# A change to a kernel

A Trainium2 kernel in Tile. Each change is traced through the code before it is run; then its result is given, and at the end why.

## The inputs

From the reference program:

~~~python
D_MODEL = 1024
BATCH = 1
SEQ = 256
DEPTH = 1
PLE_DIM = 256
EPS = 1e-6
SSD_HEADS = 16
SSD_HEAD_DIM = 64
SSD_INNER = SSD_HEADS * SSD_HEAD_DIM
SSD_GROUPS = 2
SSD_STATE = 64
SSD_CONV = 4
SSD_CHUNK = 128
SSD_CONV_CH = SSD_INNER + 2 * SSD_GROUPS * SSD_STATE
ATT_HEADS = 16
ATT_HEAD_DIM = 64
ATT_INNER = ATT_HEADS * ATT_HEAD_DIM
MOBA_BLOCK = 256
MOBA_TOPK = 3
MOBA_QCHUNK = 16
ROPE_THETA = 10000.0
IN_SPLITS = (SSD_INNER, SSD_CONV_CH, SSD_HEADS, ATT_INNER, ATT_INNER, ATT_INNER, D_MODEL, D_MODEL)
IN_WIDTH = 7440
N_GROUPS = 4
EXPERTS_PER_GROUP = 8
TOPK_IN_GROUP = 2
D_EXPERT = 256
CHUNK = 64
HEAD_SIZE = 64
D_RWKV = D_MODEL
N_RWKV_HEADS = D_RWKV // HEAD_SIZE
D_CONV = D_MODEL
CONV_WIDTH = 31
D_DECAY_LORA = 64
D_AAA_LORA = 64
D_GATE_LORA = 128
D_FF = 4 * D_MODEL
N_BRANCHES = 2
RMS_EPS = 1e-6
LN_EPS = 1e-5
GN_EPS = 64e-5
DECAY_OFFSET = 0.5
COL_RKV = 3 * D_RWKV
COL_GLU = 2 * D_CONV
COL_GATE = N_BRANCHES * D_MODEL
_drawn_inputs = setup_inputs
def setup_inputs(seed=0):
    out = dict(first_inputs(seed))
    for name, value in second_inputs(seed + 1).items():
        if name != "x":
            out[name + "_2"] = value
    return out
def setup_inputs(seed=0):
    import zlib
    import numpy as np
    out = dict(_drawn_inputs(seed))
    spreads = {}
    factors = {'b_router_group': 8.0,
     'b_router_expert': 3.037,
     'ple_norm_w': 5.988,
     'b_gate_2': 3.402,
     'aaa_a0_2': 4.016,
     'k_k_2': 47.617,
     'k_a_2': 3.591,
     'ln_x_g_2': 4.08,
     'ln_x_b_2': 8.0,
     'conv_b_2': 4.31,
     'conv_ln_g_2': 3.192,
     'conv_ln_b_2': 8.0,
     'norm_ff_g_2': 3.181}
    for name, (base, spread) in spreads.items():
        noise = np.random.default_rng([zlib.crc32(name.encode()), seed]).standard_normal(out[name].shape)
        drawn = base * np.exp(spread * noise) if base else spread * noise
        out[name] = __import__('jax').numpy.asarray(drawn.astype(out[name].dtype))
    for name, factor in factors.items():
        out[name] = (out[name] * factor).astype(out[name].dtype)
    return out
~~~

## The kernel

This version passes the check below. Parts that the changes do not touch are left out, as marked.

~~~python
from contextlib import ExitStack
import numpy as np
import concourse.bass as bass
import concourse.tile as tile
from concourse import mybir
from concourse._compat import with_exitstack
F32 = mybir.dt.float32
F32R = mybir.dt.float32r
BF = mybir.dt.bfloat16
I32 = mybir.dt.int32
AF = mybir.ActivationFunctionType
ALU = mybir.AluOpType
AX = mybir.AxisListType
T = 256
D = 1024
NEG = -1.0e30
# ... lines 17 to 59 left out
        self.at = {}
        self.n = 0
    def add(self, name, width):
        self.at[name] = (self.n, width)
# ... lines 64 to 70 left out
def pack(i):
# ... lines 72 to 101 left out
    d["w_ff2"] = np.ascontiguousarray(i["w_ff2_2"][0].reshape(8, 2, 2, 128, 2, 512).transpose(0, 4, 1, 3, 2, 5))
    d["w_l1"] = _cut(np.concatenate([i["decay_w1_2"][0], i["aaa_a1_2"][0], i["gate_g1_2"][0]], axis=1), 256)[0]
    d["w_l2"] = np.ascontiguousarray(np.concatenate([i["decay_w2_2"][0], i["aaa_a2_2"][0]], axis=0))
# ... lines 105 to 111 stand in the diff
    coff2, d["const2"] = _lay([(n, c[n]) for n in _CONST2_ORDER])
    cw = i["conv_w"][0]
    pc = [("anw", _col(i["attn_norm_w"][0])), ("snw", _col(i["ssd_norm_w"][0])),
          ("convb", _col(i["conv_b"][0])),
          ("convw", np.concatenate([_col(cw[j]) for j in range(4)], axis=1)),
          ("dskip", _col(np.repeat(i["d_skip"][0], 64))),
          ("alog", _rep(i["a_log"][0])),
          ("dtb", np.concatenate([i["dt_bias"][0].reshape(16, 1), np.zeros((112, 1), np.float32)], axis=0)),
          ("rbias", np.concatenate([_rep(i["b_router_group"][0]), _rep(i["b_router_expert"][0])], axis=1)),
          ("mnw", _col(i["moe_norm_w"][0])), ("plw", _col(i["ple_norm_w"][0])), ("mixw", _col(i["norm_mix_g_2"][0])),
# ... lines 122 to 132 left out
class Net:
    def __init__(self, ctx, tc, a, off, tap=None):
# ... lines 135 to 137 left out
        self.cst = ec(tc.tile_pool(name="cst", bufs=1))
        self.tmp = ec(tc.tile_pool(name="tmp", bufs=2))
        self.ps = ec(tc.tile_pool(name="ps", bufs=4, space=bass.MemoryType.PSUM))
        self.uid = 0
        self.rr = 0
    def pool(self, name, bufs=1, side="left"):
        return self.tc.tile_pool(name=name, bufs=bufs, side=side, reuse_waits="tile")
    def streams(self, name, raw, wsp):
        st = ExitStack()
        self.raw, self.wsp = (st.enter_context(self.pool(name + n, b)) for n, b in (("raw", raw), ("wsp", wsp)))
        return st
    def work(self, name, na8=1, na4=2):
        st = ExitStack()
        self.act = self.sub = st.enter_context(self.pool(name))
        self.na8, self.na4 = na8, na4
        return st
# ... lines 154 to 156 left out
    def name(self, s):
        self.uid += 1
        return f"{s}_{self.uid}"
    def a8(self, dt=F32, shape=(128, 8, 256), s="a"):
        return self.act.tile(list(shape), dt, name=self.name(s), tag="a8", bufs=self.na8)
    def t2(self, shape=(128, 512), dt=F32, s="t", bufs=6):
        return self.tmp.tile(list(shape), dt, name=self.name(s), tag="t2", bufs=bufs)
    def small(self, shape, dt=F32, s="s", bufs=8):
        n = int(np.prod(shape[1:]))
        assert n <= 64
        return self.tmp.tile(list(shape), dt, name=self.name(s), tag="sm", bufs=14)
    def bank(self, shape=(128, 512), tag="A", s="ps", dt=F32):
        return self.ps.tile(list(shape), dt, name=self.name(s), tag=tag, bufs=4)
    def P(self, name, j=0, n=1):
        o, w = self.off["p"][name]
        return self.par[:, o + j:o + j + n]
    def C(self, name):
        for key, t in (("c0", "const0"), ("c", "const"), ("c2", "const2")):
            if name in self.off[key]:
                o, w = self.off[key][name]
                return getattr(self, t)[:, o:o + w]
    def fetch(self, src, shape=(128, 2, 512)):
        r = self.raw.tile(list(shape), F32, name=self.name("raw"), tag="raw")
# ... lines 180 to 183 left out
        hi = self.wsp.tile(list(r.shape), F32R, name=self.name("whi"), tag="whi")
        lo = self.wsp.tile(list(r.shape), F32R, name=self.name("wlo"), tag="wlo")
# ... lines 186 to 188 left out
    def pieces(self, src, n=512):
        for p in range(4):
            yield (2 * p, 2) + self.split(self.fetch(src[p], (128, 2, n)))
    def pin(self, on=True):
# ... lines 193 to 197 left out
    def feat(self, xh, xl, src, n=4, tag="A", pieces=None, pin=lambda i: None):
        nc = self.nc
        out = [self.bank((128, 256), tag) for _ in range(n)]
        for k0, kn, hi, lo in (self.pieces(src, 128 * n) if pieces is None else pieces):
            for f in range(n):
                c = slice(f * 128, f * 128 + 128)
                for k in range(kn):
                    kt = k0 + k
# ... lines 206 to 209 left out
    def toks(self, xh, xl, src, tag="A", pin=lambda i: None):
        out = [self.bank((128, 512), tag) for _ in range(2)]
        for k0, kn, hi, lo in self.pieces(src):
            self.tok_piece(out, xh, xl, k0, k0, kn, hi, lo, 7, pin)
        return out
    def tok_piece(self, out, xh, xl, x0, k0, kn, hi, lo, last, pin=lambda i: None):
        nc = self.nc
        for tt in range(2):
            s = slice(tt * 128, tt * 128 + 128)
            for k in range(kn):
                kt = k0 + k
# ... lines 221 to 224 left out
        V = self.nc.vector
        V.tensor_scalar(r.bitcast(I32), v.bitcast(I32), -0.5, 1597463007.0, op0=ALU.mult, op1=ALU.add)
        for _ in range(3):
# ... lines 228 to 240 left out
        self.rsqrt(ss, r, self.small(tuple(ss.shape), s="sd"))
# ... lines 242 to 249 left out
        nc.vector.tensor_reduce(s2, ss, axis=AX.X, op=ALU.add)
# ... lines 251 to 253 left out
        V = nc.vector
# ... lines 255 to 257 left out
        V.tensor_scalar(k, f, float(np.log2(np.e)), MAGIC, op0=ALU.mult, op1=ALU.add)
        V.tensor_scalar(k, k, MAGIC, None, op0=ALU.subtract)
# ... lines 260 to 266 left out
        V.tensor_scalar(p, f, c[8], None, op0=ALU.mult)
# ... lines 268 to 270 left out
        V.tensor_scalar(e, k, 127.0, 8388608.0, op0=ALU.add, op1=ALU.mult)
        V.scalar_tensor_tensor(out, p, 1.0, e.bitcast(F32), op0=ALU.add, op1=ALU.mult)
    def diag(self, r, n=2):
        out = []
        for tt in range(n):
# ... lines 276 to 279 left out
    def transpose_chunk(self, X, c, xh, xl, wcol=None, dg=None):
# ... lines 281 to 301 left out
    def load_consts(self):
        nc, a = self.nc, self.a
        self.X = self.cst.tile([128, 2, 1024], F32, name="X", tag="xp")
        for tt in range(2):
            nc.sync.dma_start(self.X[:, tt, :], a["x"][:, tt, :])
        for n, pool in (("const0", self.cst), ("par", self.cst), ("const", self.c1)):
# ... lines 308 to 310 left out
        self.ident = self.C("ident")
    def rope_tables(self):
        nc = self.nc
        pos = self.act.tile([128, 256], I32, name="pos", tag="pos")
        nc.sync.dma_start(pos, self.a["pos"])
        self.identb = self.c1.tile([128, 128], BF, name="identb")
# ... lines 317 to 322 stand in the diff
        nc.vector.tensor_scalar(ang, posf, self.C("invf"), None, op0=ALU.mult)
        k = self.t2((128, 256), s="k")
        MAGIC = 12582912.0
        nc.vector.tensor_scalar(k, ang, float(1.0 / (2.0 * np.pi)), MAGIC, op0=ALU.mult, op1=ALU.add)
        nc.vector.tensor_scalar(k, k, MAGIC, None, op0=ALU.subtract)
        tp = 2.0 * np.pi
        c1 = float(np.float32(np.round(tp * 256) / 256))
        c2 = float(np.float32(np.round((tp - c1) * 2.0 ** 20) / 2.0 ** 20))
        c3 = float(np.float32(tp - c1 - c2))
        for c in (c1, c2, c3):
# ... lines 333 to 335 left out
        self.sinT = self.act.tile([128, 256], F32, name="sinT", tag="sinT")
        self.cosT = self.act.tile([128, 256], F32, name="cosT", tag="cosT")
# ... lines 338 to 347 left out
        nc.scalar.activation(t, ps, AF.Identity, scale=self.P("convw", 30 + ft), bias=self.P("convb", ft))
# ... lines 349 to 353 left out
    def softplus(self, out, x, shape):
        nc = self.nc
        V = nc.vector
# ... lines 357 to 359 left out
        V.tensor_tensor(t, t, x, op=ALU.min)
        self.exp_small(u, t, shape)
        V.tensor_scalar(t, u, 2.0, None, op0=ALU.add)
# ... lines 363 to 366 left out
        acc = self.small(shape, s="spa")
# ... lines 368 to 371 left out
        V.scalar_tensor_tensor(acc, s, 2.0, acc, op0=ALU.mult, op1=ALU.mult)
        V.tensor_scalar(t, x, 0.0, None, op0=ALU.max)
        V.tensor_tensor(out, acc, t, op=ALU.add)
    def ssd(self, xh, xl):
        nc, a = self.nc, self.a
        V, PE, S = nc.vector, nc.tensor, nc.scalar
        xbc = self.a8(s="xbc")
        bc = self.act.tile([128, 2, 256], F32, name="bc", tag="row")
# ... lines 380 to 389 left out
        def steps():
# ... lines 391 to 402 left out
            A = self.small((128, 16), s="A")
# ... lines 404 to 433 left out
        def heads(hp):
            zs, xdt = held("zs"), held("xdt")
            yg = zs
            py = self.bank((128, 256), "B")
            for j in range(2):
                h = 2 * hp + j
                g = h // 8
                pr = self.bank((128, 256), "B")
# ... lines 442 to 445 left out
                E = self.act.tile([128, 384], F32, name=self.name("E"), tag="E", bufs=3)
# ... lines 447 to 498 left out
    def attention(self, xh, xl):
        nc, a = self.nc, self.a
        V, PE, S = nc.vector, nc.tensor, nc.scalar
        scale = 0.125
# ... lines 503 to 508 left out
        def project(i, name):
            def f(c):
                raw = held(name)
# ... lines 512 to 520 left out
        def heads(hp):
            q, k, v, yh, yl = (held(n) for n in ("q", "k", "v", "ah", "al"))
            ps = [self.bank((128, 384), "B") for _ in range(2)]
            m = self.small((128, 4), s="m")
            for j in range(2):
# ... lines 526 to 529 left out
                PE.matmul(p[:, 128:384], q[r, hp, 128:256], k[r, hp, :], start=True, stop=False)
                PE.matmul(p[:, 256:384], self.identb, self.maskb, start=False, stop=True)
                V.tensor_reduce(m[:, j:j + 1], p[:, 0:128], axis=AX.X, op=ALU.max)
# ... lines 533 to 539 stand in the diff
                S.activation(P[:, j, 128:384], ps[j][:, 128:384], AF.Exp, scale=scale, bias=m[:, 2 + j:3 + j],
                             accum_out=z[:, 2 + j:3 + j])
            V.reciprocal(z, z)
            py = self.bank((128, 256), "B")
            for j in range(2):
                V.tensor_scalar(P[:, j, 0:128], P[:, j, 0:128], z[:, j:j + 1], None, op0=ALU.mult)
                V.tensor_scalar(P[:, j, 128:384], P[:, j, 128:384], z[:, 2 + j:3 + j], None, op0=ALU.mult)
                pt = self.bank((128, 384), "B")
                for b in range(3):
                    PE.transpose(pt[:, b * 128:b * 128 + 128], P[:, j, b * 128:b * 128 + 128], self.ident)
# ... lines 550 to 562 left out
        for ps in self.toks(xh, xl, wg[c]):
# ... lines 564 to 566 left out
        for tt, ps in enumerate(self.toks(yh, yl, wy[c])):
# ... lines 568 to 572 left out
    def mix1(self):
        nc, a = self.nc, self.a
        V, S = nc.vector, nc.scalar
        X = self.X
        ss = self.small((128, 2), s="ss")
        for tt in range(2):
            self.square_sum(X[:, tt, :], ss[:, tt:tt + 1], dve=bool(tt))
        dg = self.diag(self.rstd_of(ss))
        xh, xl = self.a8(F32R, s="xh"), self.a8(F32R, s="xl")
        for c in range(2):
            self.transpose_chunk(X, c, xh, xl, "anw", dg)
        self.tap("xh", xh)
        self.tap("xl", xl)
        parts, ssd = self.ssd(xh, xl)
        more, att = self.attention(xh, xl)
# ... lines 588 to 593 stand in the diff
            if op == "S":
                sh, sl = self.a8(F32R, s="sh"), self.a8(F32R, s="sl")
                self.split_act(ssd("zs"), sh, sl)
            elif op == "B":
                M = M or self.a8(shape=(128, 2, 1024), s="M")
                self.branch(M, arg[0], True, sh, sl, a["w_g"], a["w_sso"], xh, xl)
            elif op == "C":
                self.branch(M, arg[0], False, att("ah"), att("al"), a["w_g"][2:], a["w_ato"], xh, xl)
# ... lines 602 to 616 stand in the diff
            for tt in range(2):
                t = self.t2(s="xr")
                nc.gpsimd.dma_start(t, a["x"][:, tt, s])
                xr.append(t)
            for tt, ps in enumerate(self.toks(mh, ml, a["w_o"][c])):
                V.tensor_add(X1[:, tt, s], ps, xr[tt])
                self.square_sum(X1[:, tt, s], self.ss1[:, tt, c:c + 1])
            self.hT_chunk(X1, c)
        self.X1 = X1
        self.tap("X1", X1)
    def hT_chunk(self, X, c):
        nc = self.nc
        for fp in range(2 * c, 2 * c + 2):
            ps = self.bank((128, 2, 256), "B")
            for f in range(2):
                ft = 2 * fp + f
                for tt in range(2):
                    nc.tensor.transpose(ps[:, f, tt * 128:tt * 128 + 128], X[:, tt, ft * 128:ft * 128 + 128],
                                        self.ident)
            for f in range(2):
                ft = 2 * fp + f
                if f:
# ... lines 639 to 656 stand in the diff
        V, PE, S = nc.vector, nc.tensor, nc.scalar
        wr = self.wr
        ps = self.bank((128, 2, 36), "B")
        for tt in range(2):
            for kt in range(8):
                PE.matmul(ps[:, tt, :], hT[kt // 4][:, kt % 4, tt * 128:tt * 128 + 128], wr[:, kt, :], start=(kt == 0),
                          stop=(kt == 7))
        L = self.c1.tile([128, 2, 36], F32, name="L")
        for tt in range(2):
            V.scalar_tensor_tensor(L[:, tt, :], ps[:, tt, :], r[:, tt:tt + 1], self.P("rbias", 0, 36), op0=ALU.mult,
# ... lines 667 to 742 stand in the diff
                    for kt in range(8):
                        w = self.t2(s="wf")
                        nc.gpsimd.dma_start(w, a["w_gu"][bass.ds(q, 1), kt, e // 2, :, e % 2, :].rearrange("o p n -> (o p) n"))
                        for tt in range(2):
                            PE.matmul(gu[tt], hT[kt // 4][:, kt % 4, tt * 128:tt * 128 + 128], w, start=(kt == 0), stop=(kt == 7))
                    wd = [[self.t2(s="wf") for _ in range(2)] for _ in range(2)]
                    for kt in range(2):
                        for h in range(2):
                            nc.gpsimd.dma_start(wd[kt][h], a["w_dn"][bass.ds(q, 1), kt, h, e // 2, :, e % 2, :].rearrange(
# ... lines 752 to 758 stand in the diff
                        for f in range(2):
                            PE.transpose(pt[:, f * 128:f * 128 + 128], g[:, f * 128:f * 128 + 128], self.ident)
# ... lines 761 to 852 stand in the diff
            for f in range(2):
                PE.transpose(pt[:, f * 128:f * 128 + 128], g[:, f * 128:f * 128 + 128], self.ident)
            gT = self.act.tile([128, 384], F32, name=self.name("gT"), tag="E", bufs=3)
            V.tensor_copy(gT[:, 0:256], pt)
# ... lines 857 to 863 stand in the diff
            for h in range(2):
                yh, yl = (self.t2(dt=F32R, s="y") for _ in range(2))
                S.activation(yh, py[h], AF.Copy)
# ... lines 867 to 881 stand in the diff
    def ple_proj(self):
        nc, a = self.nc, self.a
        V, PE, S = nc.vector, nc.tensor, nc.scalar
        self.U = U = self.a8(shape=(128, 2, 1024), s="U")
        ph, pl = (self.t2((128, 2, 256), F32R, s="ps") for _ in range(2))
        S.activation(ph, self.p, AF.Copy)
        V.tensor_sub(pl, self.p, ph.bitcast(F32))
        for c in range(2):
            hi, lo = self.split(self.fetch(a["w_ple"][c]))
            for tt in range(2):
# ... lines 892 to 898 left out
                S.activation(U[:, tt, 512 * c:512 * c + 512], ps, AF.Copy)
    def ple(self):
        nc, a = self.nc, self.a
        V, PE, S = nc.vector, nc.tensor, nc.scalar
        X2 = self.X2
        xh, xl = self.a8(F32R, s="xh"), self.a8(F32R, s="xl")
        for c in range(2):
            self.transpose_chunk(X2, c, xh, xl, "plw")
        s2 = self.small((128, 2), s="s2")
        V.tensor_reduce(s2, self.ss2, axis=AX.X, op=ALU.add)
# ... lines 909 to 915 stand in the diff
            s = slice(512 * c, 512 * c + 512)
            for tt, ps in enumerate(self.toks(xh, xl, a["w_pg"][c])):
                g = self.t2(s="g")
                S.activation(g, ps, AF.Sigmoid, scale=r[:, tt:tt + 1])
# ... lines 920 to 922 left out
                V.tensor_mul(xw[:, tt, s], X2[:, tt, s], wrow[:, s])
                self.square_sum(xw[:, tt, s], sa[:, 1, tt, c:c + 1])
        sb = self.small((128, 2, 2), s="sb")
        V.tensor_reduce(sb, sa, axis=AX.X, op=ALU.add)
        V.tensor_scalar(sb, sb, 1.0 / D, None, op0=ALU.mult)
        v1, v2 = sb[:, 0, :], sb[:, 1, :]
# ... lines 929 to 936 left out
        for tt in range(2):
# ... lines 938 to 940 left out
    def a4(self, dt=F32, shape=(128, 4, 256), s="b"):
        return self.sub.tile(list(shape), dt, name=self.name(s), tag="a4", bufs=self.na4)
    def loras(self, xh, xl):
        nc, a = self.nc, self.a
        V, PE, S, G = nc.vector, nc.tensor, nc.scalar, nc.gpsimd
        def pieces():
            for h in range(4):
                src = self.fetch(a["w_l1"][h], (128, 2, 256))
# ... lines 949 to 955 left out
        ps = self.feat(xh, xl, None, pieces=pieces())
# ... lines 957 to 966 left out
        return self.sub.tile(list(shape), dt, name=self.name(s), tag="a2", bufs=9)
# ... lines 968 to 970 left out
        for f, ps in enumerate(self.feat(xh, xl, self.a["w_rkv"][2 * i + hf], pin=pin)):
# ... lines 972 to 977 left out
    def wkv_prep(self, hf, r, k, G):
        nc = self.nc
        V, PE, S = nc.vector, nc.tensor, nc.scalar
        KAP = float(np.exp(-0.5))
        H0, H1 = slice(0, 64), slice(64, 128)
        lw, w2, f0 = self.lor[0], self.w_l2, 4 * hf
# ... lines 984 to 993 left out
        for fp in range(2):
# ... lines 995 to 1013 left out
            E = self.t2((128, 2, 256), s="E1")
# ... lines 1015 to 1039 left out
    def inv_root(self, ps, mul, add, floor):
# ... lines 1041 to 1047 left out
        pt = self.bank((8, 256), "B")
        for tt in range(2):
# ... lines 1050 to 1054 left out
        ps = self.bank((128, 256), tag)
        for tt in range(2):
# ... lines 1057 to 1060 left out
        for tt in range(2):
# ... lines 1062 to 1068 left out
    def blocks(self, hf, AR, BK):
        nc = self.nc
        V, PE, S, G = nc.vector, nc.tensor, nc.scalar, nc.gpsimd
        H = lambda h: slice(64 * h, 64 * h + 64)
        wm = self.C("wmask")[:, None, :].to_broadcast([128, 4, 128])
        GG = self.sub.tile([128, 2, 4, 4, 128], F32, name=self.name("G"), tag="G")
# ... lines 1075 to 1080 left out
        sy, W = (self.sub.tile([128, 16, 16], F32, name=self.name(n), tag=n, bufs=1) for n in ("sy", "W"))
# ... lines 1082 to 1085 left out
        E = REC(nc)
# ... lines 1087 to 1098 left out
    def wkv(self, hf, AR, BK, v, fac, GG):
        nc = self.nc
        V, PE, S, G = nc.vector, nc.tensor, nc.scalar, nc.gpsimd
# ... lines 1102 to 1167 left out
        def step(c, St, T, uv, bt, nv):
            if c == 0:
                R = nv
            else:
# ... lines 1172 to 1175 left out
                R = w4("R", "R")
# ... lines 1177 to 1205 left out
        T, R = [], []
# ... lines 1207 to 1218 left out
        V, PE, S = nc.vector, nc.tensor, nc.scalar
# ... lines 1220 to 1249 left out
        G = self.nc.gpsimd
# ... lines 1251 to 1269 left out
        V, PE, S, G = nc.vector, nc.tensor, nc.scalar, nc.gpsimd
        cv = lambda n: self.keep.tile([128, 256], F32, name=self.name(n), tag="cv", bufs=5)
        pm = self.bank((128, 256), "A")
        for ft in range(8):
# ... lines 1274 to 1277 left out
        for ft in range(8):
# ... lines 1279 to 1285 left out
        for tt in range(2):
# ... lines 1287 to 1289 left out
        for ft in range(8):
# ... lines 1291 to 1295 left out
    def mix2(self, late):
        nc, a = self.nc, self.a
        V, PE, S, G = nc.vector, nc.tensor, nc.scalar, nc.gpsimd
# ... lines 1299 to 1309 left out
    def branches(self, xh, xl, y, up):
        nc, a = self.nc, self.a
        V, G = nc.vector, nc.gpsimd
# ... lines 1313 to 1325 left out
        k0, k1, gates, st = {}, {}, {}, [{}, {}]
# ... lines 1327 to 1374 left out
        for tt, ps in enumerate(self.toks(xh, xl, a["w_g2"][c], pin=pin)):
# ... lines 1376 to 1378 left out
    def glu(self, xh, xl, up, c, pin):
        nc, a = self.nc, self.a
        V, S, G = nc.vector, nc.scalar, nc.gpsimd
        sg = self.keep.tile([128, 4, 256], F32, name=self.name("sg"), tag="gt", bufs=4)
        for f, ps in enumerate(self.feat(xh, xl, a["w_glu"][2 + c], pin=pin)):
            S.activation(sg[:, f, :], ps, AF.Sigmoid)
        for f, ps in enumerate(self.feat(xh, xl, a["w_glu"][c])):
            V.tensor_mul(up[:, 4 * c + f, 30:286], ps, sg[:, f, :])
    def gated(self, gt, zh, zl, w, pin):
        for tt, ps in enumerate(self.toks(zh, zl, w, pin=pin)):
            self.nc.vector.tensor_mul(gt[:, tt], ps, gt[:, tt])
    def merge2(self, y, gates, post):
        nc, a = self.nc, self.a
        V, S, G = nc.vector, nc.scalar, nc.gpsimd
# ... lines 1393 to 1415 left out
    def ffn(self):
        nc, a = self.nc, self.a
        V, PE, S, G = nc.vector, nc.tensor, nc.scalar, nc.gpsimd
# ... lines 1419 to 1421 left out
        V.tensor_reduce(rf, self.ssf, axis=AX.X, op=ALU.add)
        V.tensor_scalar(rf, rf, 1.0 / D, 1e-6, op0=ALU.mult, op1=ALU.add)
        V.reciprocal(rf, rf)
        acc = [[self.bank(tag="A", s="acc") for _ in range(2)] for _ in range(2)]
# ... lines 1426 to 1435 left out
        for c in range(8):
            fh, fl = nxt
            if c < 7:
                nxt = hidden(c + 1)
            for h in range(2):
                for p in range(2):
# ... lines 1442 to 1448 stand in the diff
                s = slice(512 * h, 512 * h + 512)
                V.scalar_tensor_tensor(XC[:, tt, s], acc[tt][h], rf[:, tt:tt + 1], XC[:, tt, s], op0=ALU.mult,
                                       op1=ALU.add)
                self.square_sum(XC[:, tt, s], so[:, tt, h:h + 1])
        s2 = self.small((128, 2), s="s2")
        V.tensor_reduce(s2, so, axis=AX.X, op=ALU.add)
        r = self.rstd_of(s2)
        xw = self.t2(s="xw")
        G.tensor_mul(xw, XC[:, 0, 0:512], wrow[:, 0:512])
        for tt in range(2):
            for h in range(2):
                s = slice(512 * h, 512 * h + 512)
                if tt + h:
                    V.scalar_tensor_tensor(XC[:, tt, s], XC[:, tt, s], r[:, tt:tt + 1], wrow[:, s], op0=ALU.mult,
                                           op1=ALU.mult)
# ... lines 1464 to 1487 stand in the diff
        with n.pool("keep") as n.keep:
            n.x2 = [n.keep.tile([128, 8, 256], F32R, name=m, tag=m) for m in ("xh2", "xl2")]
            with n.work("p3", 5):
                n.ple()
            n.mix2(late)
        with n.work("p4", 1, 6):
            n.ffn()
    return n
def kernel(**inputs):
# ... lines 1497 to 1503 stand in the diff
    a["out"] = nc.dram_tensor("out_0", (T, D), F32, kind="ExternalOutput").ap()
    with tile.TileContext(nc) as tc:
        net(tc, a, off)
    r = _run(nc, [{"in_" + n: v for n, v in arrays.items()}], core_ids=[0])
    return r.results[0]["out_0"].reshape(1, T, D)
~~~

## The check

Each version is built for the chip and then run in the instruction-level simulator with its race detector on. The run must end, and the outputs must be finite and agree with the reference within bounds. A version can fail by a data race, a semaphore race, a deadlock, NaN or inf, wrong values, a read of memory that it has not written, or a refusal by the build. The simulator fills memory that was never written with NaN and refuses most reads of bytes that still belong to an earlier tile. Tile gives a tile its slot at its first write; tiles of one tag take their slots in the order in which the code first writes them, while other ready work may be reordered; a deadlock over slots is found when the kernel is built.

## Change 1, to the kernel above

~~~diff
--- before.py
+++ after.py
@@ -105,7 +105,7 @@
     d["w_l3"] = np.ascontiguousarray(i["gate_g2_2"][0])
     d["b_g2"] = np.ascontiguousarray(_rep(i["b_gate_2"][0]))
     d["rows"] = np.ascontiguousarray(np.stack([_rep(i[n].reshape(-1)) for n in
-                                               ("moe_norm_w", "final_norm_w", "norm_final_g_2")]))
+                                               ("final_norm_w", "norm_final_g_2")]))
     c = _consts()
     coff0, d["const0"] = _lay([(n, c[n]) for n in _CONST0_ORDER])
     coff, d["const"] = _lay([(n, c[n]) for n in _CONST_ORDER])
@@ -317,6 +317,9 @@
         nc.gpsimd.tensor_copy(self.identb, self.ident)
         self.maskb = self.c1.tile([128, 128], BF, name="maskb")
         nc.gpsimd.tensor_copy(self.maskb, self.C("mneg"))
+        self.onesb, self.ltb = (self.c1.tile([128, 128], BF, name=n) for n in ("onesb", "ltb"))
+        nc.gpsimd.tensor_copy(self.onesb, self.C("ones"))
+        nc.gpsimd.tensor_copy(self.ltb, self.C("trilt"))
         posf = self.t2((128, 256), s="posf")
         nc.vector.tensor_copy(posf, pos)
         ang = self.t2((128, 256), s="ang")
@@ -533,7 +536,8 @@
                 V.tensor_reduce(m[:, 2 + j:3 + j], p[:, 128:384], axis=AX.X, op=ALU.max)
             V.tensor_scalar(m, m, -scale, None, op0=ALU.mult)
             z = self.small((128, 4), s="z")
-            P = self.act.tile([128, 2, 384], F32, name=self.name("P"), tag="P", bufs=2)
+            P = self.act.tile([128, 1024], F32, name=self.name("P"), tag="P", bufs=2)[:, 0:768].rearrange(
+                "p (j t) -> p j t", j=2)
             for j in range(2):
                 S.activation(P[:, j, 0:128], ps[j][:, 0:128], AF.Exp, scale=scale, bias=m[:, j:j + 1],
                              accum_out=z[:, j:j + 1])
@@ -588,6 +592,7 @@
         parts.update(more)
         parts["r"] = self.rope_tables
         parts["P"] = self.expert_early
+        self.wi, self.early = 0, []
         M = None
         for tok in PROG1.split():
             op, arg = tok[0], [int(n) for n in tok[1:]]
@@ -602,15 +607,15 @@
             else:
                 parts[op](*arg)
         mh, ml = self.a8(F32R, s="mh"), self.a8(F32R, s="ml")
+        self.expert_early(4)
         for c in range(2):
             self.transpose_chunk(M, c, mh, ml)
+        self.expert_early(2)
         X1 = self.cst.tile([128, 2, 1024], F32, name="X1", tag="xp")
         self.ss1 = self.c1.tile([128, 2, 2], F32, name="ss1")
         self.hT = [self.mw.tile([128, 4, 256], F32, name=f"hT{c}", tag="mw") for c in range(2)]
         self.wr = self.c1.tile([128, 8, 36], F32, name="wr")
         nc.gpsimd.dma_start(self.wr, a["w_r"])
-        self.mrow = self.mw.tile([128, 1024], F32, name="mrow", tag="mw")
-        nc.gpsimd.dma_start(self.mrow, a["rows"][0])
         for c in range(2):
             s = slice(512 * c, 512 * c + 512)
             xr = []
@@ -639,18 +644,21 @@
                     nc.vector.tensor_scalar(self.hT[c][:, ft % 4, :], ps[:, f, :], self.P("mnw", ft), None, op0=ALU.mult)
                 else:
                     nc.scalar.activation(self.hT[c][:, ft % 4, :], ps[:, f, :], AF.Copy, scale=self.P("mnw", ft))
-    def first_max(self, v, n, m):
+    def first_max(self, v, shape, m):
         nc = self.nc
         V = nc.vector
         V.tensor_reduce(m, v, axis=AX.X, op=ALU.max)
-        eq, oh = (self.small((128, 2, n), s="fm") for _ in range(2))
-        ix = self.small((128, 2), s="ix")
-        io = self.C("iota")[:, None, 0:n].to_broadcast([128, 2, n])
-        V.tensor_tensor(eq, v, m.unsqueeze(2).to_broadcast([128, 2, n]), op=ALU.is_equal)
+        eq, oh = (self.small(shape, s="fm") for _ in range(2))
+        ix = self.small(shape[:-1], s="ix")
+        io = self.C("iota")[:, 0:shape[-1]]
+        for _ in shape[1:-1]:
+            io = io.unsqueeze(1)
+        io = io.to_broadcast(list(shape))
+        bc = lambda t: t.unsqueeze(len(shape) - 1).to_broadcast(list(shape))
+        V.tensor_tensor(eq, v, bc(m), op=ALU.is_equal)
         V.scalar_tensor_tensor(eq, eq, -64.0, io, op0=ALU.mult, op1=ALU.add)
         V.tensor_reduce(ix, eq, axis=AX.X, op=ALU.min)
-        V.tensor_scalar(ix, ix, 64.0, None, op0=ALU.add)
-        V.tensor_tensor(oh, io, ix.unsqueeze(2).to_broadcast([128, 2, n]), op=ALU.is_equal)
+        V.tensor_tensor(oh, eq, bc(ix), op=ALU.is_equal)
         return oh
     def route(self, hT, r):
         nc, a = self.nc, self.a
@@ -667,76 +675,67 @@
                                    op1=ALU.add)
         self.tap("L", L)
         sm = lambda sh, s: self.small(sh, s=s)
-        b8 = lambda t: t.unsqueeze(2).to_broadcast([128, 2, 8])
-        gl, el = L[:, :, 0:4], L[:, :, 4:36]
+        g4, g8, ge8 = (128, 2, 4), (128, 8), (128, 8, 8)
+        b8 = lambda t: t.unsqueeze(2).to_broadcast(list(ge8))
+        gl = L[:, :, 0:4]
+        el = self.c1.tile([128, 8, 8], F32, name="el")
+        V.tensor_copy(el.rearrange("p (t g) e -> p t (g e)", g=4), L[:, :, 4:36])
+        m1, m2 = sm(g8, "m1"), sm(g8, "m2")
+        o1 = self.first_max(el, ge8, m1)
+        e2 = sm(ge8, "e2")
+        V.scalar_tensor_tensor(e2, o1, NEG, el, op0=ALU.mult, op1=ALU.add)
+        o2 = self.first_max(e2, ge8, m2)
         gm, gs = sm((128, 2), "gm"), sm((128, 2), "gs")
-        goh = self.first_max(gl, 4, gm)
-        ge = sm((128, 2, 4), "ge")
-        V.tensor_tensor(ge, gl, gm.unsqueeze(2).to_broadcast([128, 2, 4]), op=ALU.subtract)
+        goh = self.first_max(gl, g4, gm).rearrange("p t g -> p (t g)")
+        sel = self.c1.tile([128, 2, 32], BF, name="sel")
+        se = sm(ge8, "se")
+        V.tensor_add(se, o1, o2)
+        V.tensor_tensor(sel.rearrange("p t (g e) -> p (t g) e", g=4), se, b8(goh), op=ALU.mult)
+        ge = sm(g4, "ge")
+        V.tensor_tensor(ge, gl, gm.unsqueeze(2).to_broadcast(list(g4)), op=ALU.subtract)
         S.activation(ge, ge, AF.Exp)
         V.tensor_reduce(gs, ge, axis=AX.X, op=ALU.add)
         gw = sm((128, 2), "gw")
         V.reciprocal(gw, gs)
-        pr = sm((128, 2, 32), "pr")
-        es = sm((128, 2, 8), "es")
-        for tt in range(2):
-            V.tensor_tensor(pr[:, tt, :].rearrange("p (e g) -> p e g", g=4),
-                            el[:, tt, :].rearrange("p (g e) -> p e g", g=4),
-                            goh[:, tt, None, :].to_broadcast([128, 8, 4]), op=ALU.mult)
-        V.tensor_reduce(es, pr.rearrange("p t (e g) -> p t e g", g=4), axis=AX.X, op=ALU.add)
-        m1, m2 = sm((128, 2), "m1"), sm((128, 2), "m2")
-        o1 = self.first_max(es, 8, m1)
-        e2 = sm((128, 2, 8), "e2")
-        V.scalar_tensor_tensor(e2, o1, NEG, es, op0=ALU.mult, op1=ALU.add)
-        o2 = self.first_max(e2, 8, m2)
-        w1, w2 = sm((128, 2), "w1"), sm((128, 2), "w2")
+        w1, w2 = sm(g8, "w1"), sm(g8, "w2")
         V.tensor_sub(w2, m2, m1)
         S.activation(w2, w2, AF.Exp)
         V.tensor_scalar(w1, w2, 1.0, None, op0=ALU.add)
         V.reciprocal(w1, w1)
-        V.tensor_mul(w1, w1, gw)
+        V.tensor_mul(w1.rearrange("p (t g) -> p t g", g=4), w1.rearrange("p (t g) -> p t g", g=4),
+                     gw.unsqueeze(2).to_broadcast(list(g4)))
+        V.tensor_mul(w1, w1, goh)
         V.tensor_mul(w2, w2, w1)
-        ew, se = sm((128, 2, 8), "ew"), sm((128, 2, 8), "se")
-        V.tensor_add(se, o1, o2)
-        V.tensor_tensor(ew, o1, b8(w1), op=ALU.mult)
+        comb = self.c1.tile([128, 2, 33], F32, name="comb")
+        V.tensor_tensor(o1, o1, b8(w1), op=ALU.mult)
         V.tensor_tensor(o2, o2, b8(w2), op=ALU.mult)
-        V.tensor_add(ew, ew, o2)
-        comb = self.c1.tile([128, 2, 32], F32, name="comb")
-        sel = self.c1.tile([128, 2, 32], F32, name="sel")
-        for out, v in ((comb, ew), (sel, se)):
-            for tt in range(2):
-                V.tensor_tensor(out[:, tt, :].rearrange("p (g e) -> p g e", g=4),
-                                goh[:, tt, :].unsqueeze(2).to_broadcast([128, 4, 8]),
-                                v[:, tt, None, :].to_broadcast([128, 4, 8]), op=ALU.mult)
+        V.tensor_add(comb[:, :, 0:32], o1.rearrange("p (t g) e -> p t (g e)", g=4),
+                     o2.rearrange("p (t g) e -> p t (g e)", g=4))
+        V.tensor_copy(comb[:, :, 32], r)
         self.tap("comb", comb)
         ps = self.bank((128, 3, 32), "B")
-        ones, lt = self.C("ones"), self.C("trilt")
-        for o, ls in ((0, (lt,)), (1, (ones, lt)), (2, (ones, ones))):
+        for o, ls in ((0, (self.ltb,)), (1, (self.onesb, self.ltb)), (2, (self.onesb, self.onesb))):
             for n, l in enumerate(ls):
                 PE.matmul(ps[:, o, :], l, sel[:, n, :], start=(n == 0), stop=(n == len(ls) - 1))
         rank = self.c1.tile([128, 2, 32], F32, name="rank")
         V.scalar_tensor_tensor(rank, ps[:, 0:2, :], 1.0, sel, op0=ALU.add, op1=ALU.mult)
-        V.tensor_scalar(rank, rank, -1.0, None, op0=ALU.add)
         cnt = sm((128, 1), "cnt")
         V.tensor_reduce(cnt, ps[:, 2, :], axis=AX.X, op=ALU.max)
         cnti = self.c1.tile([1, 1], I32, name="cnti")
         V.tensor_copy(cnti, cnt[0:1, :])
         return comb, rank, cnti
-    def overflow(self, hn, comb, rank, cnti):
+    def overflow(self, acc, comb, rank, cnti):
         nc, a, tc = self.nc, self.a, self.tc
         V, PE, S = nc.vector, nc.tensor, nc.scalar
         cv = nc.values_load(cnti[0:1, 0:1], min_val=0, max_val=256)
         with tc.If(cv > 32):
             wo = [self.c1.tile([128, 2, 36], F32, name=f"wo{i}") for i in range(2)]
             V.memset(wo[0], 0.0)
-            V.scalar_tensor_tensor(wo[0][:, :, 0:32], rank, 32.0, comb, op0=ALU.is_ge, op1=ALU.mult)
+            V.scalar_tensor_tensor(wo[0][:, :, 0:32], rank, 32.0, comb[:, :, 0:32], op0=ALU.is_gt, op1=ALU.mult)
+            for tt in range(2):
+                V.tensor_scalar(wo[0][:, tt, :], wo[0][:, tt, :], comb[:, tt, 32:33], None, op0=ALU.mult)
             V.memset(wo[1], 0.0)
             hT = self.hT
-            for ft in range(8):
-                pt = self.bank((128, 256), "B")
-                for tt in range(2):
-                    PE.transpose(pt[:, tt * 128:tt * 128 + 128], hn[:, tt, ft * 128:ft * 128 + 128], self.ident)
-                V.tensor_copy(hT[ft // 4][:, ft % 4, :], pt)
             with tc.For_i(0, 8) as q:
                 for e in range(4):
                     gu = [self.bank(tag="B") for _ in range(2)]
@@ -752,7 +751,7 @@
                                 "o p n -> (o p) n"))
                     for tt in range(2):
                         g = self.act.tile([128, 384], F32, name=self.name("go"), tag="E", bufs=3)
-                        S.activation(g[:, 0:256], gu[tt][:, 0:256], AF.Silu)
+                        S.activation(g[:, 0:256], gu[tt][:, 0:256], AF.Silu, scale=comb[:, tt, 32:33])
                         V.scalar_tensor_tensor(g[:, 0:256], g[:, 0:256], wo[0][:, tt, e:e + 1], gu[tt][:, 256:512],
                                                op0=ALU.mult, op1=ALU.mult)
                         pt = self.bank((128, 256), "B")
@@ -761,92 +760,98 @@
                         gT = self.act.tile([128, 384], F32, name=self.name("gT"), tag="E", bufs=3)
                         V.tensor_copy(gT[:, 0:256], pt)
                         for h in range(2):
-                            py = self.bank(tag="B")
                             for kt in range(2):
-                                PE.matmul(py, gT[:, kt * 128:kt * 128 + 128], wd[kt][h], start=(kt == 0),
-                                          stop=(kt == 1))
-                            x = self.X1[:, tt, 512 * h:512 * h + 512]
-                            V.tensor_add(x, py, x)
+                                PE.matmul(acc[tt][h], gT[:, kt * 128:kt * 128 + 128], wd[kt][h], start=False, stop=False,
+                                          skip_group_check=True)
                 V.tensor_copy(wo[1][:, :, 0:32], wo[0][:, :, 4:36])
                 V.tensor_copy(wo[0][:, :, 0:32], wo[1][:, :, 0:32])
-    def expert_piece(self, src):
-        nr = len(self.ring)
-        if self.wi < len(self.early):
-            w = self.early[self.wi]
+    def expert_fetch(self):
+        a, n = self.a, self.wi
+        q, k = divmod(n, 24)
+        src = a["w_gu"][q, k // 2, k % 2] if k < 16 else a["w_dn"][q, (k - 16) // 4, (k - 16) // 2 % 2, k % 2]
+        pool, tag = self.ring[n % len(self.ring)]
+        if tag != "a8":
+            w = pool().tile([128, 2, 512], F32, name=self.name("we"), tag=tag)
+        elif self.half is None:
+            self.half = self.a8(shape=(128, 4, 512), s="we")
+            w = self.half[:, 0:2]
         else:
-            pool, tag = self.ring[self.wi % nr]
-            w = pool.tile([128, 2, 512], F32, name=self.name("we"), tag=tag)
-            self.nc.sync.dma_start(w, src)
+            w, self.half = self.half[:, 2:4], None
+        self.nc.sync.dma_start(w, src)
         self.wi += 1
-        return w
-    def expert_early(self):
-        self.early = []
-        self.wi = 0
-        for i in range(NEARLY):
-            w = self.mw.tile([128, 2, 512], F32, name=self.name("we"), tag="mw")
-            self.nc.sync.dma_start(w, self.a["w_gu"][0, i // 2, i % 2])
-            self.early.append(w)
+        self.early.append(w)
+    def expert_early(self, *n):
+        for _ in range(int("".join(map(str, n)))):
+            self.expert_fetch()
+    def expert_piece(self):
+        if not self.early:
+            self.expert_fetch()
+        return self.early.pop(0)
     def moe(self):
         nc, a = self.nc, self.a
         V, PE, S = nc.vector, nc.tensor, nc.scalar
         X1 = self.X1
+        self.expert_early(NFIRST - self.wi)
         s2 = self.small((128, 2), s="s2")
         V.tensor_reduce(s2, self.ss1, axis=AX.X, op=ALU.add)
         r = self.rstd_of(s2)
-        hn = self.a8(shape=(128, 2, 1024), s="hn")
-        for tt in range(2):
-            S.activation(hn[:, tt, :], X1[:, tt, :], AF.Copy, scale=r[:, tt:tt + 1])
-            nc.gpsimd.tensor_mul(hn[:, tt, :], hn[:, tt, :], self.mrow)
         comb, rank, cnti = self.route(self.hT, r)
-        self.overflow(hn, comb, rank, cnti)
-        wsl = self.c1.tile([128, 8], F32, name="wsl")
+        wsl, rsl = (self.c1.tile([128, 8], F32, name=n) for n in ("wsl", "rsl"))
         acc = [[self.bank(tag="A", s="acc") for _ in range(2)] for _ in range(2)]
+        for h in range(2):
+            for tt in range(2):
+                PE.matmul(acc[tt][h], self.ident, X1[:, tt, 512 * h:512 * h + 512], start=True, stop=False,
+                          skip_group_check=True)
         io = self.C("iota")[:, None, :].to_broadcast([128, 4, 32])
         def gather(q):
-            Pm = self.act.tile([128, 2, 128], F32, name=self.name("Pm"), tag="Pm", bufs=2)
+            Pm = self.act.tile([128, 2, 128], F32, name=self.name("Pm"), tag=("sinT", "cosT")[q % 2])
             for tt in range(2):
-                V.tensor_tensor(Pm[:, tt, :].rearrange("p (e r) -> p e r", r=32), io,
-                                rank[:, tt, 4 * q:4 * q + 4].unsqueeze(2).to_broadcast([128, 4, 32]),
-                                op=ALU.is_equal)
-            xg = self.a4(shape=(128, 8, 128), s="xg")
+                V.scalar_tensor_tensor(Pm[:, tt, :].rearrange("p (e r) -> p e r", r=32), io, 1.0,
+                                       rank[:, tt, 4 * q:4 * q + 4].unsqueeze(2).to_broadcast([128, 4, 32]),
+                                       op0=ALU.add, op1=ALU.is_equal)
+            xg = self.act.tile([128, 8, 128], F32, name=self.name("xg"), tag="P", bufs=2)
             for f4 in range(2):
                 ps = self.bank((128, 4, 128), "B")
                 for f in range(4):
                     ft = 4 * f4 + f
                     for tt in range(2):
-                        PE.matmul(ps[:, f, :], hn[:, tt, ft * 128:ft * 128 + 128], Pm[:, tt, :], start=(tt == 0),
+                        PE.matmul(ps[:, f, :], X1[:, tt, ft * 128:ft * 128 + 128], Pm[:, tt, :], start=(tt == 0),
                                   stop=(tt == 1))
-                if f4:
-                    V.tensor_copy(xg[:, 4:8, :], ps)
-                else:
-                    S.activation(xg[:, 0:4, :], ps, AF.Copy)
+                V.tensor_mul(xg[:, 4 * f4:4 * f4 + 4, :], ps,
+                             self.P("mnw", 4 * f4, 4).unsqueeze(2).to_broadcast([128, 4, 128]))
             return Pm, xg
         def slots(q, Pm):
-            ps = self.bank((128, 288), "B")
+            ps = self.bank((128, 320), "B")
             for tt in range(2):
-                PE.matmul(ps[:, 0:32], Pm[:, tt, :], comb[:, tt, :], start=(tt == 0), stop=(tt == 1))
+                PE.matmul(ps[:, 0:33], Pm[:, tt, :], comb[:, tt, :], start=(tt == 0), stop=(tt == 1))
             for tt in range(2):
-                PE.transpose(ps[:, 32 + 128 * tt:160 + 128 * tt], Pm[:, tt, :], self.ident)
+                PE.transpose(ps[:, 64 + 128 * tt:192 + 128 * tt], Pm[:, tt, :], self.ident)
             wm = self.small((128, 32), s="wm")
             V.tensor_mul(wm, ps[:, 0:32], self.C("smask")[:, 32 * q:32 * q + 32])
+            V.tensor_copy(rsl[:, q:q + 1], ps[:, 32:33])
             V.tensor_reduce(wsl[:, q:q + 1], wm, axis=AX.X, op=ALU.add)
-            PT = self.act.tile([128, 256], F32R, name=self.name("PT"), tag="PT", bufs=2)
-            S.activation(PT, ps[:, 32:288], AF.Copy)
+            V.tensor_mul(wsl[:, q:q + 1], wsl[:, q:q + 1], rsl[:, q:q + 1])
+            PT = self.act.tile([128, 256], F32R, name=self.name("PT"), tag=("pos", "row")[q % 2])
+            S.activation(PT, ps[:, 64:320], AF.Copy)
             return PT
         nxt = gather(0)
         for q in range(8):
             Pm, xg = nxt
+            if q:
+                PT = slots(q, Pm)
             gu = self.bank(tag="B")
             for kt in range(8):
-                w = [self.expert_piece(a["w_gu"][q, kt, i]) for i in range(2)]
+                w = [self.expert_piece() for i in range(2)]
                 for e in range(4):
                     PE.matmul(gu[32 * e:32 * e + 32, :], xg[:, kt, 32 * e:32 * e + 32], w[e // 2][:, e % 2, :],
                               start=(kt == 0), stop=(kt == 7), skip_group_check=True)
-            PT = slots(q, Pm)
+            if q == 0:
+                self.overflow(acc, comb, rank, cnti)
+                PT = slots(q, Pm)
             if q < 7:
                 nxt = gather(q + 1)
             g = self.act.tile([128, 384], F32, name=self.name("ge"), tag="E", bufs=3)
-            S.activation(g[:, 0:256], gu[:, 0:256], AF.Silu)
+            S.activation(g[:, 0:256], gu[:, 0:256], AF.Silu, scale=rsl[:, q:q + 1])
             V.scalar_tensor_tensor(g[:, 0:256], g[:, 0:256], wsl[:, q:q + 1], gu[:, 256:512], op0=ALU.mult,
                                    op1=ALU.mult)
             pt = self.bank((128, 256), "B")
@@ -857,7 +862,7 @@
             py = [self.bank(tag="B") for _ in range(2)]
             for kt in range(2):
                 for h in range(2):
-                    w = [self.expert_piece(a["w_dn"][q, kt, h, i]) for i in range(2)]
+                    w = [self.expert_piece() for i in range(2)]
                     for e in range(4):
                         PE.matmul(py[h][32 * e:32 * e + 32, :], gT[:, kt * 128 + 32 * e:kt * 128 + 32 * e + 32],
                                   w[e // 2][:, e % 2, :], start=(kt == 0), stop=(kt == 1), skip_group_check=True)
@@ -867,15 +872,15 @@
                 V.tensor_sub(yl, py[h], yh.bitcast(F32))
                 for tt in range(2):
                     for n, y in enumerate((yh, yl)):
-                        PE.matmul(acc[tt][h], PT[:, tt * 128:tt * 128 + 128], y, start=(q == 0 and n == 0),
-                                  stop=(q == 7 and n == 1))
+                        PE.matmul(acc[tt][h], PT[:, tt * 128:tt * 128 + 128], y, start=False, stop=(q == 7 and n == 1),
+                                  skip_group_check=True)
         self.ss2 = self.cst.tile([128, 2, 2], F32, name="ss2")
         self.p = self.t2((128, 2, 256), s="p")
         nc.sync.dma_start(self.p, a["pT"])
         for h in range(2):
             for tt in range(2):
                 x = X1[:, tt, 512 * h:512 * h + 512]
-                V.tensor_add(x, acc[tt][h], x)
+                V.tensor_copy(x, acc[tt][h])
                 self.square_sum(x, self.ss2[:, tt, h:h + 1])
         self.X2 = X1
         self.tap("X2", X1)
@@ -909,7 +914,7 @@
         r = self.rstd_of(s2)
         self.ple_proj()
         wrow = self.act.tile([128, 1024], F32, name="wrow2", tag="row")
-        nc.gpsimd.dma_start(wrow, a["rows"][1])
+        nc.gpsimd.dma_start(wrow, a["rows"][0])
         xw = self.a8(shape=(128, 2, 1024), s="xw")
         sa = self.small((128, 2, 2, 2), s="sa")
         for c in range(2):
@@ -1442,7 +1447,7 @@
                     hi, lo = self.split(self.fetch(a["w_ff2"][c, h, p]))
                     self.tok_piece([acc[0][h], acc[1][h]], fh, fl, 2 * p, 4 * c + 2 * p, 2, hi, lo, 31)
         wrow = self.act.tile([128, 1024], F32, name="wrow3", tag="row")
-        G.dma_start(wrow, a["rows"][2])
+        G.dma_start(wrow, a["rows"][1])
         so = self.small((128, 2, 2), s="so")
         for tt in range(2):
             for h in range(2):
@@ -1464,24 +1469,24 @@
                 else:
                     S.activation(XC[:, tt, s], xw, AF.Copy, scale=r[:, tt:tt + 1])
                 nc.sync.dma_start(a["out"][128 * tt:128 * tt + 128, s], XC[:, tt, s])
-PROG1 = "X0 X1 T Z0 Z1 W D0 D1 Y5 Y6 Y0 Y1 Y2 v1 r Y3 Y4 Y7 N q0 q1 R0 k0 S k1 R1 v0 B1 A0 P A1 A2 B0 A3 A4 A5 A6 A7 C0 C1"
+PROG1 = "X0 X1 T Z0 Z1 W D0 D1 Y5 Y6 Y0 Y1 Y2 v1 r Y3 Y4 Y7 N q0 q1 R0 k0 S k1 R1 v0 B1 A0 P12 A1 A2 B0 A3 A4 A5 A6 A7 P6 C0 C1"
 PROG = "K0 L K2! K1 A0 B0 U0 C0 M0 U1 M0 M0 M0 M0 O0! R0 R1 R2! A1 P6 B1 M1 M1 M1 C2 C7! C3 G0 P4 G2! M1 C5 C1 M1 G3 O1 G1 S! D1 D0!"
 STEPS = "m0 p0,m1 p1 s0,m2 p2 s1,m3 p3 s2,s3"
 REC = lambda nc: nc.gpsimd
-NEARLY = 9
-NMORE = 11
+NEARLY = 12
+NFIRST = 38
 @with_exitstack
 def net(ctx, tc, a, off, tap=None, upto=99):
     n = Net(ctx, tc, a, off, tap)
-    with n.pool("mw", NEARLY + 3, side="right") as n.mw, n.pool("c1") as n.c1:
+    with n.pool("mw", NEARLY + 2, side="right") as n.mw, n.pool("c1") as n.c1:
         with n.streams("s1", 4, 3):
+            mw, raw, wsp = ((lambda p: lambda: p)(p) for p in (n.mw, n.raw, n.wsp))
+            n.ring = [(mw, "mw")] * NEARLY + [(None, "a8")] * 16 + [(raw, "raw")] * 4
+            n.ring += [(wsp, "whi"), (wsp, "wlo")] * 3 + [(mw, "mw")] * 2
+            n.half = None
             with n.work("p1", 8):
                 n.load_consts()
                 n.mix1()
-            with n.pool("mw2", NMORE) as mw2, n.work("p2", 1):
-                n.ring = [(n.mw, "mw")] * NEARLY + [(mw2, "mw2")] * NMORE
-                n.ring += [(n.raw, "raw"), (n.wsp, "whi"), (n.wsp, "wlo")] * 3 + [(n.raw, "raw")]
-                n.ring += [(n.mw, "mw")] * 3
                 n.moe()
     late = ctx.enter_context(ExitStack())
     with n.streams("s2", 3, 3):
@@ -1497,7 +1502,7 @@
     import concourse.bacc as _bacc
     from concourse.bass_utils import run_bass_kernel_spmd as _run
     arrays, off = pack(inputs)
-    nc = _bacc.Bacc("TRN2", target_bir_lowering=False, num_devices=1)
+    nc = _bacc.Bacc("TRN2", target_bir_lowering=False, num_devices=1, dynamic_dma_scratch_size=4096)
     a = {}
     for name, v in arrays.items():
         a[name] = nc.dram_tensor("in_" + name, v.shape, mybir.dt.from_np(v.dtype), kind="ExternalInput").ap()
~~~

### Trace

1. The hunks in order.
   - `rows` loses its first entry, and the reads become `[0]` in `ple` and `[1]` in `ffn`.
   - `onesb` and `ltb` are new BF tiles in c1.
   - Tag P grows from 3072 to 4096 bytes, with 2 slots.
   - `expert_early` now runs at P12 and P6, then with 4, 2 and 14 pieces. `mrow` goes.
   - `first_max` takes a shape. `route` works on all 8 (t, g) pairs, `comb` is 33 wide, `sel` is BF, and `rank` counts from 1.
   - `overflow` adds into `acc`, scaled by r, and moves inside trip q=0.
   - `gather` reads X1. Pm takes sinT/cosT, xg takes P, and PT takes pos/row.
   - `acc` opens with ident times X1. The final add becomes a copy.
   - The ring is rebuilt, pool p2 goes, and the DMA scratch becomes 4096.

2. Rows. The stack holds (final_norm_w, norm_final_g_2). `a["rows"][0]` feeds wrow2 and `[1]` feeds wrow3, the same data as before. The only printed reader of the old row 0 was `mrow`, and it is gone.

3. `first_max` on ge8 = (128, 8, 8). `small` allows 64 elements, and 8*8 = 64. `eq` is io-64 where v equals m and io elsewhere. The minimum is first_index-64, and `oh = (eq == ix)` marks one element, since other values are distinct or at least 0. `io` gets one unsqueeze and `bc` unsqueezes at 2. For g4 the same lines give [128,2,4]. The result is unchanged.

4. Do the small tiles (14 slots) deadlock now that r, m1 and o1 live longer? First writes run s2, r, sd, m1, eq, ix, o1, e2, m2, eq, ix, o2, gm, eq, ix, goh, se, ge, gs, gw, w2, w1. A strict rotation would put goh, sixteenth, on r, which is read later by `tensor_copy(comb[:, :, 32], r)`. The old order had goh seventh and o2 twenty-first, with goh read after that, and it built. Slots are therefore taken as they fall free. At w1 the live tiles are about r, o1, o2, goh, gw, w2 and w1, which is below 14.

5. Router values. For each group w1 = gw*goh/(1+exp(m2-m1)) and w2 = exp(m2-m1)*w1. Multiplying by goh zeroes the groups not chosen, so comb equals the old product. In `sel.rearrange("p t (g e) -> p (t g) e")` the strides are t 32 and g 8, so they merge. The values 0 and 1 are exact in BF, and both matmul operands are BF with fp32 PSUM. `rank = (ps+1)*sel` is 1-based, with 0 for none.

6. Consumers of rank. Pm tests `io + 1 == rank`: slot 0 matches rank 1, slot 31 matches rank 32, and rank 0 never matches. Overflow takes `rank > 32`, the exact complement, and `cv > 32` agrees. No token is lost or counted twice.

7. Where does the norm scale go? xg is X1 gathered, times mnw, without r. `slots` forms rsl from comb column 32 through `ps[:, 0:33]`, and wsl is multiplied by rsl. Then g = silu(rsl*gate)*wsl*up, where wsl carries the r for up. An empty slot gives rsl 0 and g 0. Overflow uses `scale=comb[:, tt, 32:33]` and wo times r, over hT = X1ᵀ*mnw. The algebra matches. Column 32 is written in `route` before either reader.

8. PSUM `acc`. Four tag-A banks are opened by `PE.matmul(acc[tt][h], self.ident, X1..., start=True, stop=False)`, a full 128×512 each. All later matmuls have start=False, so the bits are set on every quadrant and column and each one adds. By the Trainium skill's PSUM page a `first_mm` in that bank would clear them, and no other group enters these banks. X1 is already inside, so `tensor_copy(x, acc)` replaces the add correctly. X1's last reader, gather(7), is traced before that copy, and the tracked write-after-read holds it back.

9. Tag B, 4 slots, at overflow in q=0. The outer gu is live, plus two inner gu and one pt, so 4. The old py is gone, so it fits. The second pt waits for the first one's V copy, which is earlier work. The slots bank comes after overflow. In q≥1, slots releases its bank through its own readers.

10. Ring: 12 mw + 16 a8 halves + 4 raw + 6 whi/wlo + 2 mw = 40. Halves start at n=12, an even number. P6 takes 12..17 (three tiles), then 18..21 (two), 22..23 (one), 24..27 (two). 192 pieces wrap to index 31, so pairs never split. Piece order: k<16 gives (kt, i), then (kt, h, i), as the consumer pops them. `P12` parses as [1,2], and joining the digits gives 12.

11. a8 slots, 8 in all. After A7: xh, xl, ah, al, M and three early tiles, 8. The lines that allocate the attention tiles are left out. After C1, M plus five early tiles is 6, and mh and ml make 8. The piece pair at 22 needs M's slot, and M's transposes come before it. Tiles 24..27 take mh and ml after `w_o`. Every wait points to earlier traced work. Is mw enough? 12 early + 2 hT = 14 = NEARLY+2. Piece 38 comes after 38 pops, so early slots free first, even with hT held to overflow.

12. Reused tags. Pm is 1024 bytes in sinT (1024), and PT is 1024 in pos (1024) or row (2048). xg is exactly 4096 in P. With one slot each, Pm(q+2) is written after slots(q), and PT(q+2) after trip q's last matmul. `we` tiles are 4096 bytes, like raw and whi, and `half` is 8192, like a8.

13. Space in p1: mw +8192, P +2048, onesb and ltb +512, el +256, rsl and comb about +40, sel -128, so about 10920 bytes. The scratch gives back 12288. The sum rises by less than it frees.

14. Is a 4096-byte scratch enough for gpsimd DMAs? At 16 bytes a descriptor that is 256 per partition of the ring. The printed ones (`w_r`, xr, rows, wf) are 128-row copies whose innermost runs look contiguous. Some gpsimd code is left out, and the Trainium skill does not say how the builder checks this size.

15. onesb and ltb are written in `rope_tables` ("r" in PROG1) from the constants, before `route`. SBUF to SBUF on gpsimd is legal. `trilt` and `ones` must already be loaded there. Their group's line is left out, but the old `route` reached them before the second half.

16. Forecast: no fault follows from the printed lines. The riskiest new access is the overflow's start=False matmul into `acc`, closed by the identity matmul with start=True ahead of it. What remains is the tight a8 count and the smaller scratch, both a matter for the build.

Verdict before the run: it passes the check (chance of passing: 80 in 100).

### Result

The version deadlocked.

~~~text
DeadlockException: Deadlock detected!
Tile Pm_705_3809 (needed by I-3810, InstTensorScalarPtr from kernel.py::809) is waiting for a slot of tag 'sinT' of pool 'p1' (bufs=1); all of that tag's slots are held by Pm_598_3325.
Tile Pm_740_3962 (needed by I-3963, InstTensorScalarPtr from kernel.py::809) is waiting for a slot of tag 'cosT' of pool 'p1' (bufs=1); all of that tag's slots are held by Pm_686_3694.
Tile we_751_4010 (needed by I-4011, InstDMACopy from kernel.py::780) is waiting for a slot of tag 'raw' of pool 's1raw' (bufs=4); all of that tag's slots are held by we_559_3192, we_560_3194, we_561_3196, we_562_3198.
Tile we_763_4055 (needed by I-4056, InstDMACopy from kernel.py::780) is waiting for a slot of tag 'whi' of pool 's1wsp' (bufs=3); all of that tag's slots are held by we_563_3200, we_565_3204, we_567_3208.
Tile we_764_4057 (needed by I-4058, InstDMACopy from kernel.py::780) is waiting for a slot of tag 'wlo' of pool 's1wsp' (bufs=3); all of that tag's slots are held by we_564_3202, we_566_3206, we_568_3210.
Tile ps_603_3416 (needed by I-3396, BassTileConditionalBlock from kernel.py::731) is waiting for a slot of tag 'B' of pool 'ps' (bufs=4); only 1 of that tag's slots is held (by ps_602_3349), but this control-flow block can't start until as many are free as its body uses.
Tile we_732_3912 (needed by I-3913, InstDMACopy from kernel.py::780) is waiting for a slot of tag 'mw' of pool 'mw' (bufs=14); all of that tag's slots are held by hT0_2986, hT1_2987, we_703_3801, we_704_3803, we_714_3843, we_715_3845, we_716_3851, we_717_3853, we_718_3859, we_719_3861, we_720_3867, we_721_3869, we_730_3904, we_731_3906.
Tile we_736_3934 (needed by I-3935, InstDMACopy from kernel.py::780) is waiting for a slot of tag 'a8' of pool 'p1' (bufs=8); all of that tag's slots are held by we_447_2630, we_510_2947, we_511_2950, we_516_2981, we_557_3186, we_558_3189, we_734_3920, we_735_3927.
[cut]
~~~

## Trying a fix

The tag B line is the root: `ps_603`, the first bank of the `overflow` body, cannot be placed while `ps_602` is held. After `Pm_598`, the names run xg, two gather banks, then `gu`, so `ps_602` is trip 0's `gu`. Its readers, the Silu and the product, stand after the overflow call. The unrolled body names two `gu` and two `pt` per expert and so likely claims all 4 banks before it starts; step 9 counted banks live one at a time. The other printed waits follow from the stalled trip; the message is cut. The new call inside trip 0 set it off. A repair can reach the block with no bank of tag B held and with tag E free; after trip 0's last matmul both hold, and the call stays in that trip.

~~~diff
--- before.py
+++ after.py
@@ -847,5 +847,4 @@
                               start=(kt == 0), stop=(kt == 7), skip_group_check=True)
             if q == 0:
-                self.overflow(acc, comb, rank, cnti)
                 PT = slots(q, Pm)
             if q < 7:
@@ -875,4 +874,6 @@
                         PE.matmul(acc[tt][h], PT[:, tt * 128:tt * 128 + 128], y, start=False, stop=(q == 7 and n == 1),
                                   skip_group_check=True)
+            if q == 0:
+                self.overflow(acc, comb, rank, cnti)
         self.ss2 = self.cst.tile([128, 2, 2], F32, name="ss2")
         self.p = self.t2((128, 2, 256), s="p")
~~~

At the new place `gu`, `pt`, `py`, `g`, `gT` and the y tiles have all had their last readers traced, so tags B, E and t2 can drain before the block. `hT` is held longer, but piece 38, the first new fetch after the early ones, is traced only in trip 1. The open `acc` banks still only add. Remaining risk: the smaller DMA scratch or a value fault that the deadlock hid. Chance of passing: 80 in 100.

The patched version passed the check.

The run confirms that, with the call after trip 0's last matmul, the build finds slots for everything and the outputs pass; the patched version was not run on a chip. The patch cures the fault. It gives up the place of `overflow` between the gate-up matmuls and the Silu of trip 0. Before the loop, ahead of the outer `gu`, looks like another place; it was not run. That the body takes all 4 banks follows from the message: three were free and the block still could not start, and the patched build shows that 4 are enough.

## Why change 1 failed

The rule is the message's own, leaving aside slots already held by tiles that the body uses, like `acc`: a conditional block starts only when as many slots of a tag are free as its body uses. A slot released only by work that cannot run before the block is therefore still held when the block wants to start. Here the Silu that reads `gu` takes its scale from `rsl`, which `slots` fills through a tag B bank that is first written after the body's banks. Before the change, `self.overflow(hn, comb, rank, cnti)` stood ahead of the first gather and of the outer `gu`, so no expert bank was held across it.

On a chip. The build stops while the instructions are being ordered, so no program exists and nothing reaches a chip.

The trace in hindsight. The forecast was wrong at step 9. It reached four banks by letting the second `pt` wait for the first one's copy, as if the conditional body were ordinary work that takes its slots one by one. A Tile `If` is scheduled as one discrete unit, so rotation inside the body could not be relied on to lower its demand. The warning was in the printed code: the call sits between the matmuls into `gu` and the Silu that reads it, in a tag of four slots.

Step 11's "Every wait points to earlier traced work" was tested for a8. The same test, made for tag B, would have failed, because the block waits on readers traced behind it. Step 16's "no fault follows from the printed lines" is false for the same reason. It named the accumulation as the riskiest access and saw the build's risk in a8 and the scratch, not in tag B. The patched version keeps the accumulation, the a8 plan and the 4096-byte scratch, and it passed.

To carry over. When a Tile conditional or loop block stands between a tile's write and the read that frees it, and the body does not use that tag's held tiles, add that tag's held slots to the slots that the body uses, since the body's must all be free before it starts. Where the sum exceeds the tag's slots, enough of the held ones that the block does not use must be released by work that does not itself have to wait for the block.
